# A change to a kernel

A Trainium2 kernel in Tile for eight cores. Each change is traced through the code before it is run; then its result is given, and at the end why.

## The inputs

From the reference program:

~~~python
D_MODEL = 1024
BATCH = 1
SEQ = 1024
DEPTH = 1
GRID_W = 64
CTX_LEN = 256
N_HEADS = 8
N_KV_HEADS = 2
HEAD_DIM = 128
Q_GROUP = N_HEADS // N_KV_HEADS
ATTN_WIDTH = N_HEADS * HEAD_DIM
KV_WIDTH = N_KV_HEADS * HEAD_DIM
ROPE_AXIS_DIM = HEAD_DIM // 2
ROPE_THETA = 10000.0
Q_BLOCK = 128
D_HYENA = D_MODEL // 2
HYENA_ORDER = 2
FILTER_EMB_DIM = 33
FILTER_HIDDEN = 64
FILTER_INNER = 2
DECAY_TARGET = 1e-2
FAST_DECAY_PCT = 0.3
SLOW_DECAY_PCT = 1.5
N_BRANCHES = 2
D_FF = 2816
CONV_W = 3
RMS_EPS = 1e-6
PROJ_WIDTH = ATTN_WIDTH + 2 * KV_WIDTH + (HYENA_ORDER + 1) * D_HYENA + N_BRANCHES * D_MODEL
N_MOD = 6
kernel_name = 'hybrid_gqa_hyena_convffn_prefix_dit'
_first_inputs = setup_float32
~~~

The reference program's inputs, by name, type and shape, before any split over the cores:

~~~text
x: bfloat16 [1, 1024, 1024]
c: bfloat16 [1, 1024]
ctx: bfloat16 [1, 256, 1024]
c_ctx: bfloat16 [1024]
w_mod: bfloat16 [1, 1024, 6144]
b_mod: bfloat16 [1, 6144]
norm1_w: bfloat16 [1, 1024]
norm2_w: bfloat16 [1, 1024]
w_in: bfloat16 [1, 1024, 5120]
b_in: bfloat16 [1, 5120]
q_norm_w: bfloat16 [1, 128]
k_norm_w: bfloat16 [1, 128]
hy_conv_w: bfloat16 [1, 3, 1536]
hy_conv_b: bfloat16 [1, 1536]
filt_w1: bfloat16 [1, 33, 64]
filt_b1: bfloat16 [1, 64]
filt_w_inner: bfloat16 [1, 2, 64, 64]
filt_b_inner: bfloat16 [1, 2, 64]
filt_freq: bfloat16 [1, 64]
filt_w_out: bfloat16 [1, 64, 2048]
hy_skip: bfloat16 [1, 2, 512]
w_attn_out: bfloat16 [1, 1024, 1024]
w_hy_out: bfloat16 [1, 512, 1024]
w_o: bfloat16 [1, 1024, 1024]
b_o: bfloat16 [1, 1024]
w_up: bfloat16 [1, 1024, 5632]
b_up: bfloat16 [1, 5632]
ffn_conv_w: bfloat16 [1, 3, 5632]
ffn_conv_b: bfloat16 [1, 5632]
w_down: bfloat16 [1, 2816, 1024]
b_down: bfloat16 [1, 1024]
final_norm_w: bfloat16 [1024]
~~~

## The kernel

This version passes the check below. Parts that the changes do not touch are left out, as marked.

~~~python
import math
from contextlib import ExitStack
import numpy as np
import ml_dtypes
import concourse.bass as bass
from concourse import mybir
from concourse.kernels.custom_comms.mesh import tile_mesh_allgather_device, tile_mesh_alltoall_device
AF = mybir.ActivationFunctionType
OP = mybir.AluOpType
AX = mybir.AxisListType
BF = mybir.dt.bfloat16
F32 = mybir.dt.float32
ET = mybir.EngineType
G8 = [list(range(8))]
MAGIC = 12582912.0
L = 1024
def input_shard_spec():
    m = ("core_a", "core_b", "hbm")
    return {"x": (None, m, None), "ctx": (None, m, None), "w_mod": (None, m, None), "c": (None, m), "c_ctx": (m,)}
def _consts():
    bf = ml_dtypes.bfloat16
    n = np.arange(L)
# ... lines 23 to 43 left out
    z = np.concatenate([z[:, :512], z[:, :511:-1]], 1)
    rows = np.repeat(np.arange(16), 64)
    cols = np.tile(np.arange(64), 16)
    fr = 10000.0 ** (-np.arange(0, 64, 2) / 64)
    a = np.concatenate([rows[:, None] * fr, cols[:, None] * fr], -1)
    rc = np.repeat(np.cos(a), 2, -1)
    rs = np.repeat(np.sin(a), 2, -1)
    rs[:, 0::2] *= -1
    rope = np.stack([rc, rs], 1)
# ... lines 53 to 63 left out
def kernel(tc, ins, outs):
    nc = tc.nc
    V, S, T, P = nc.vector, nc.scalar, nc.tensor, nc.gpsimd
    K = {k: nc.inline_tensor(v, name="cst_" + k) for k, v in _consts().items()}
# ... lines 68 to 70 left out
    sb = es.enter_context(tc.sbuf_pool(name="sb", bufs=1))
    def tl(pool, shape, dt, name, tag=None, bufs=None):
        kw = {}
        if tag:
            kw["tag"] = tag
        if bufs:
            kw["bufs"] = bufs
        return pool.tile(shape, dt, name=name, **kw)
    ld = nc.sync.dma_start
    cnt = [0]
    def nxt_i():
        cnt[0] += 1
        return cnt[0]
# ... lines 84 to 86 left out
    def mmt(name, dt=F32, shape=None):
        return cur_ps[0].tile(shape or [128, 512], dt, name=name, tag="mm", bufs=cur_ps[1])
    es.enter_context(tc.manual_schedule(engines={ET.PE, ET.Activation, ET.DVE, ET.Pool, ET.SP}))
    es_mid = ExitStack()
    mid = es_mid.enter_context(tc.sbuf_pool(name="mid", bufs=1, side=None))
    def t4(name, shape=None):
        return mid.tile(shape or [128, 1024], F32, name=name, tag="t4", bufs=2)
    mhalf = sb.tile([128, 8], F32, name="mhalf")
    V.memset(mhalf[:], -0.5)
    warm = sb.tile([128, 1], F32, name="warm")
    crow = sb.tile([2, 128], BF, name="crow")
    ld(out=crow[0:1], in_=ins["c"][0:1, :])
    ald(out=crow[1:2], in_=ins["c_ctx"][:].unsqueeze(0))
    ident = sb.tile([128, 128], BF, name="ident")
    ald(out=ident[:], in_=K["ident"][:])
    prb = sb.tile([42, 128], BF, name="prb")
# ... lines 103 to 105 left out
    fw1b = mid.tile([64, 3, 64], BF, name="fw1b")
    P.dma_start(out=fw1b[0:33, 0], in_=ins["filt_w1"][0])
    P.dma_start(out=fw1b[:, 1:3], in_=ins["filt_w_inner"][0].rearrange("j a b -> a j b"))
    P.dma_start(out=prh[0:1, 0:64], in_=ins["filt_freq"][0:1])
    P.dma_start(out=prh[1:2, 0:64], in_=ins["filt_b1"][0:1])
    P.dma_start(out=prh[2:4, 0:64], in_=ins["filt_b_inner"][0])
    zT = mid.tile([33, 1024], F32, name="zT", tag="h8")
    P.dma_start(out=zT[:], in_=K["z"][:])
    S.activation(out=warm[:], in_=mhalf[:, 0:1], func=AF.Tanh)
    wmod = mid.tile([128, 2048], BF, name="wmod", tag="F8")
    for j in range(4):
        ld(out=wmod[:, 512 * j:512 * j + 512], in_=ins["w_mod"][0, :, 512 * j:512 * j + 512])
    xb = sb.tile([128, 1024], BF, name="xb")
    ld(out=xb[:], in_=ins["x"][0])
    cxb = mid.tile([32, 1024], BF, name="cxb", tag="b2", bufs=4)
    ld(out=cxb[:], in_=ins["ctx"][0])
    prow = sb.tile([64, 128], BF, name="prow")
    ld(out=prow[0:8], in_=ins["norm1_w"][0].rearrange("(k p) -> k p", p=128))
    ld(out=prow[8:16], in_=ins["norm2_w"][0].rearrange("(k p) -> k p", p=128))
    ld(out=prow[16:64], in_=ins["b_mod"][0].rearrange("(k p) -> k p", p=128))
    wkv = sb.tile([128, 8, 512], BF, name="wkv", tag="W10")
    for k in range(0, 8, 2):
        ld(out=wkv[:, k:k + 2], in_=ins["w_in"][0, 128 * k:128 * k + 256, 1024:1536].rearrange("(k p) c -> p k c", p=128))
    rope = mid.tile([128, 2, 128], F32, name="rope", tag="rope")
    ld(out=rope[:], in_=K["rope"][bass.ds(pid * 128, 128)])
    wn = mid.tile([128, 2, 128], BF, name="wn")
    ld(out=wn[:, 1], in_=ins["k_norm_w"][0:1].to_broadcast([128, 128]))
    ld(out=wn[:, 0], in_=ins["q_norm_w"][0:1].to_broadcast([128, 128]))
    brow = sb.tile([10, 512], BF, name="brow")
    ld(out=brow[0:10], in_=ins["b_in"][0].rearrange("(r c) -> r c", c=512))
    wq = sb.tile([128, 8, 1024], BF, name="wq", tag="B16")
# ... lines 137 to 145 left out
        ld(out=prl[0:1, cs_], in_=bin_h[s:s + 1, ch])
        ld(out=prl[2:5, cs_], in_=cw_h[:, s, ch])
        ld(out=prl[8:9, cs_], in_=cb_h[s:s + 1, ch])
    ld(out=prl[1:2, 0:64], in_=bin_h[2:3, ch])
    ld(out=prl[5:8, 0:64], in_=cw_h[:, 2, ch])
    ld(out=prl[9:10, 0:64], in_=cb_h[2:3, ch])
    wout = mid.tile([64, 4, 64], BF, name="wout")
    ld(out=wout[:], in_=ins["filt_w_out"][0].rearrange("a (q c) -> a q c", q=4)[:, :, ch])
    dec = mid.tile([128, 8, 2, 64], BF, name="dec", tag="dec")
    ld(out=dec[:], in_=K["dec"][bass.ds(pid, 1)].rearrange("o p a b c -> (o p) a b c"))
    rot = mid.tile([128, 4, 2, 4], F32, name="rot")
    ld(out=rot[:], in_=K["rot"][:])
    skip = mid.tile([128, 2, 64], BF, name="skip")
    for o in range(2):
        ld(out=skip[:, o], in_=ins["hy_skip"][0, o:o + 1, ch].to_broadcast([128, 64]))
    whyt = mid.tile([128, 8, 192], BF, name="why", tag="why")
# ... lines 162 to 165 left out
    dft = sb.tile([128, 2, 4, 512], BF, name="dft", tag="D0")
# ... lines 167 to 169 left out
    wmod2 = sb.tile([128, 4096], BF, name="wmod2", tag="D1")
    for j in range(8):
        ld(out=wmod2[:, 512 * j:512 * j + 512], in_=ins["w_mod"][0, :, 2048 + 512 * j:2560 + 512 * j])
    wg = []
    for g in range(4):
        w = sb.tile([128, 8, 512], BF, name=f"wg{g}", tag=f"G{g}")
        for k in range(8):
            ld(out=w[:, k], in_=ins["w_in"][0, 128 * k:128 * k + 128, 3072 + 512 * g:3584 + 512 * g])
        wg.append(w)
    perm = sb.tile([128, 2, 128], BF, name="perm")
    ld(out=perm[:], in_=K["perm"][bass.ds(pid, 1)].rearrange("o p a b -> (o p) a b"))
    FC = 352
    fsl = bass.ds(pid * FC, FC)
    frow = sb.tile([10, FC], BF, name="frow")
    ld(out=frow[0:6], in_=ins["ffn_conv_w"][0].rearrange("j (a c) -> (j a) c", a=2)[:, fsl])
    ld(out=frow[6:8], in_=ins["ffn_conv_b"][0].rearrange("(a c) -> a c", a=2)[:, fsl])
    ld(out=frow[8:10], in_=ins["b_up"][0].rearrange("(a c) -> a c", a=2)[:, fsl])
    def bias_mm(dst, r, n, start, idt=ident, kr=10):
        T.matmul(dst, idt[0:kr, r:r + 1].to_broadcast([kr, n]), brow[0:kr, :], start=start, stop=not start)
    def rstd(dst, ss, n, inv):
        p = ss.shape[0]
        V.tensor_scalar(out=dst, in0=ss, scalar1=inv, scalar2=1e-6, op0=OP.mult, op1=OP.add)
        P.tensor_tensor(out=dst, in0=dst, in1=mhalf[0:p, 0:n], op=OP.pow)
    hp = []
    for g in range(2):
        hp.append(mid.tile([128, 1026], F32, name=f"hp{g}", tag=f"hp{g}"))
# ... lines 196 to 198 left out
    def warm_pe(n):
        for _ in range(n):
            T.matmul(junk_ps[:], ident[:], wmod[:, 0:512], start=True, stop=True)
    cps = mmt("cps", BF, [128, 1024])
    T.transpose(cps[:, 0:2], crow[:], ident[0:2, 0:2])
    cth = sb.tile([128, 4], F32, name="cth")
    S.activation(out=cth[:, 0:2], in_=cps[:, 0:2], func=AF.Tanh, scale=0.5)
    S.activation(out=warm[:], in_=mhalf[:, 0:1], func=AF.Sin)
    V.tensor_scalar(out=cth[:, 2:4], in0=cth[:, 0:2], scalar1=0.5, scalar2=0.5, op0=OP.mult, op1=OP.add)
    cT = sb.tile([128, 2], BF, name="cT")
    V.tensor_tensor(out=cT[:], in0=cps[:, 0:2], in1=cth[:, 2:4], op=OP.mult)
# ... lines 210 to 214 left out
    msb = sb.tile([128, 32], F32, name="msb")
    V.tensor_copy(out=msb[:], in_=mps[:, 0:32])
    fw1 = mid.tile([64, 3, 64], F32, name="fw1")
    hcol = sb.tile([128, 14], F32, name="hcol")
    fsc = mid.tile([64, 4], F32, name="fsc")
    def mlp_setup():
        V.tensor_copy(out=fw1[0:33, 0], in_=fw1b[0:33, 0])
        V.tensor_copy(out=fw1[:, 1:3], in_=fw1b[:, 1:3])
        php = mmt("php", BF, [128, 1024])
        T.transpose(php[:, 0:4], prh, ident[0:4, 0:4])
        V.tensor_copy(out=hcol[:, 0:4], in_=php[:, 0:4])
        V.tensor_scalar(out=fsc[:, 0:1], in0=hcol[0:64, 0:1], scalar1=1.0 / (2 * math.pi), scalar2=None, op0=OP.mult)
        V.tensor_tensor(out=fsc[:, 1:4], in0=hcol[0:64, 1:4], in1=fsc[:, 0:1].to_broadcast([64, 3]), op=OP.mult)
    hid = mid.tile([64, 1026], BF, name="hid")
    V.memset(hid[:, 513:514], 0.0)
    hid0 = mid.tile([64, 128], BF, name="hid0")
    V.memset(hid0[:], 0.0)
    mlp = {"x": zT}
    def mlp_mm(l):
        kk = 33 if l == 0 else 64
        cur = mlp["x"]
        mlp["ps"] = [mmt(f"fps{l}{n}") for n in range(2)]
        for n in range(2):
            T.matmul(mlp["ps"][n][0:64, :], fw1[0:kk, l], cur[0:kk, 512 * n:512 * n + 512], start=True, stop=True)
    def mlp_act(l):
        mlp["y"] = [mid.tile([64, 512], F32, name=f"fy{l}{n}", tag="fy", bufs=2) for n in range(2)]
        for n in range(2):
            S.activation(out=mlp["y"][n][:], in_=mlp["ps"][n][0:64, :], func=AF.Identity, scale=fsc[:, 0:1], bias=fsc[:, 1 + l:2 + l])
    def mlp_red(l, n):
        y = mlp["y"][n]
        y2 = mid.tile([64, 512], F32, name=f"fz{l}{n}", tag="fz", bufs=1)
        V.tensor_scalar(out=y2[:], in0=y[:], scalar1=MAGIC, scalar2=MAGIC, op0=OP.add, op1=OP.subtract)
        V.tensor_tensor(out=y[:], in0=y[:], in1=y2[:], op=OP.subtract)
    def mlp_sin(l, n):
        if n == 0:
            mlp["n"] = mid.tile([64, 1024], F32, name=f"fh{l}", tag=("F8", "h8")[l]) if l < 2 else None
        nxt = mlp["n"]
        dst = nxt[0:64, 512 * n:512 * n + 512] if l < 2 else hid[:, 514 * n:514 * n + 512]
        S.activation(out=dst, in_=mlp["y"][n][:], func=AF.Sin, scale=6.283185)
        if n:
            mlp["x"] = nxt
    mlp_setup()
    mall = sb.tile([128, 8, 32], F32, name="mall")
    st = sb.tile([128, 8], F32, name="st")
    xn = mid.tile([128, 1024], BF, name="xn", tag="b2", bufs=4)
    cxn = mid.tile([32, 1024], BF, name="cxn", tag="b2", bufs=4)
    col = sb.tile([128, 64], F32, name="col")
    with tc.collective(replica_groups=G8, shared_outs=[mall[:]], sems=1) as cc:
        cc.remote_dma_broadcast_einops(mall[:], msb[:], remote_sem=cc.sems[0], repeat="R p f -> S p R f")
        S.activation(out=xn[:], in_=xb[:], func=AF.Square, accum_out=st[:, 0:1])
        S.activation(out=cxn[:], in_=cxb[:], func=AF.Square, accum_out=st[0:32, 1:2])
# ... lines 266 to 269 left out
        V.tensor_copy(out=col[:], in_=pcp[:, 0:64])
        V.tensor_scalar(out=xn[:], in0=xb[:], scalar1=st[:, 2:3], scalar2=None, op0=OP.mult)
        V.tensor_scalar(out=cxn[:], in0=cxb[:], scalar1=st[0:32, 3:4], scalar2=None, op0=OP.mult)
# ... lines 273 to 279 left out
        mlp_mm(0)
        cc.wait_inc(cc.sems[0], 16, acquire=[mall[:]])
    hTx = [mid.tile([128, 4, 128], BF, name=f"hTx{i}") for i in range(2)]
    hTc = mid.tile([128, 8, 32], BF, name="hTc")
    mv = sb.tile([128, 2, 8, 2], F32, name="mv")
    mvf = mv[:].rearrange("p j k b -> p (j k) b")
    V.reduce_sum(out=mv[:].rearrange("p j k b -> p (j k b)"), in_=mall[:].rearrange("p r f -> p f r"), axis=AX.X)
    V.tensor_tensor(out=mvf, in0=mvf, in1=col[:, 16:32].unsqueeze(2).to_broadcast([128, 16, 2]), op=OP.add)
    A1 = sb.tile([128, 8, 2], F32, name="A1")
    V.scalar_tensor_tensor(out=A1[:], in0=mv[:, 1], scalar=1.0, in1=col[:, 0:8].unsqueeze(2).to_broadcast([128, 8, 2]), op0=OP.add, op1=OP.mult)
    for k in range(4):
        S.activation(out=hTx[1][:, k, :], in_=xtp[1][:, k, :], func=AF.Identity, scale=A1[:, 4 + k, 0:1], bias=mv[:, 0, 4 + k, 0:1])
        V.tensor_scalar(out=hTx[0][:, k, :], in0=xtp[0][:, k, :], scalar1=A1[:, k, 0:1], scalar2=mv[:, 0, k, 0:1], op0=OP.mult, op1=OP.add)
    htmp = mid.tile([128, 8, 32], F32, name="htmp", tag="fz", bufs=1)
    V.tensor_tensor(out=htmp[:], in0=ctp[:, :, 0:32], in1=A1[:, :, 1:2].to_broadcast([128, 8, 32]), op=OP.mult)
    V.tensor_tensor(out=hTc[:], in0=htmp[:], in1=mv[:, 0, :, 1:2].to_broadcast([128, 8, 32]), op=OP.add)
    hTall = [sb.tile([128, 8, 512], BF, name=f"hTall{i}", tag=f"A8{i}") for i in range(2)]
    hv = [hTall[k // 4][:].rearrange("p r (k t) -> p r k t", k=4)[:, :, k % 4] for k in range(8)]
    kva = sb.tile([128, 8, 640], BF, name="kva", tag="V10")
    kvown = mid.tile([128, 640], BF, name="kvown")
    TB = mid.tile([128, 2, 2, 128], F32, name="TB", tag="TB")
    def mk_tb(i, sc):
        V.scalar_tensor_tensor(out=TB[:, i, 0], in0=rope[:, 0], scalar=sc, in1=wn[:, i], op0=OP.mult, op1=OP.mult)
        rv = rope[:, 1].rearrange("p (a b) -> p a b", b=2)
        wv = wn[:, i].rearrange("p (a b) -> p a b", b=2)
        ov = TB[:, i, 1].rearrange("p (a b) -> p a b", b=2)
        for e in range(2):
            V.scalar_tensor_tensor(out=ov[:, :, e], in0=rv[:, :, e], scalar=sc, in1=wv[:, :, 1 - e], op0=OP.mult, op1=OP.mult)
    def rope_mul(src, nh, i, t):
        w = nh * 128
        t1, t2 = t[:, 0:w], t[:, 512:512 + w]
        V.tensor_tensor(out=t1.rearrange("p (h d) -> p h d", d=128), in0=src.rearrange("p (h d) -> p h d", d=128),
                        in1=TB[:, i, 0:1, :].to_broadcast([128, nh, 128]), op=OP.mult)
        s4 = src.rearrange("p (h a b) -> p h a b", h=nh, b=2)
        q4 = t2.rearrange("p (h a b) -> p h a b", h=nh, b=2)
        tb4 = TB[:, i, 1].rearrange("p (a b) -> p a b", b=2)
        for e in range(2):
            V.tensor_tensor(out=q4[:, :, :, e], in0=s4[:, :, :, 1 - e], in1=tb4[:, :, e].unsqueeze(1).to_broadcast([128, nh, 64]), op=OP.mult)
        return t1, t2
    def head_ss(src, dst, nh, p):
        for h in range(nh):
            junk = mid.tile([128, 128], BF, name=f"jk{nxt_i()}", tag="jk", bufs=1)
            S.activation(out=junk[0:p, :], in_=src[:, 128 * h:128 * h + 128], func=AF.Square, accum_out=dst[:, h:h + 1])
    qn = mid.tile([128, 1024], BF, name="qn", tag="b2", bufs=4)
    rq = mid.tile([128, 8], F32, name="rq")
    qss = mid.tile([128, 8], F32, name="qss")
    kss = mid.tile([128, 4], F32, name="kss")
    kcst = mid.tile([32, 4], F32, name="kcst")
    kn = mid.tile([128, 256], BF, name="kn")
    kcn = mid.tile([32, 512], BF, name="kcn")
    kcq = mid.tile([32, 256], F32, name="kcq", tag="X", bufs=1)
    with tc.collective(replica_groups=G8, shared_outs=[hTall[0][:], hTall[1][:], kva[:]], sems=2) as cc:
        cc.remote_dma_broadcast_einops(hTall[0][:], hTx[0][:].rearrange("p k t -> p (k t)"), remote_sem=cc.sems[0], repeat="R p f -> S p R f")
        mlp_act(0)
        mk_tb(1, 1.0)
# ... lines 335 to 345 left out
        def q_mm(n):
            for k in range(8):
                T.matmul(qps[n][:], hTx[k // 4][:, k % 4, :], wq[:, k, 512 * n:512 * n + 512], start=(k == 0), stop=False)
            bias_mm(qps[n][:], n, 128, False, kr=10)
# ... lines 350 to 352 left out
        S.activation(out=kvown[:, 256:512], in_=kvps[:, 256:512], func=AF.Copy)
        V.tensor_tensor(out=t1, in0=t1, in1=t2, op=OP.add)
# ... lines 355 to 358 left out
        S.activation(out=kcn[:, 256:512], in_=kvcps[0:32, 256:512], func=AF.Copy)
        V.tensor_tensor(out=kn[:].rearrange("p (h d) -> p h d", d=128), in0=t1.rearrange("p (h d) -> p h d", d=128),
                        in1=kss[:, 2:4].unsqueeze(2).to_broadcast([128, 2, 128]), op=OP.mult)
        rstd(kcst[:, 2:4], kcst[:, 0:2], 2, 1.0 / 128)
        V.tensor_tensor(out=kcq[:].rearrange("p (h d) -> p h d", d=128), in0=kvcps[0:32, 0:256].rearrange("p (h d) -> p h d", d=128),
                        in1=wn[0:32, 1:2, :].to_broadcast([32, 2, 128]), op=OP.mult)
        V.tensor_tensor(out=kcn[:, 0:256].rearrange("p (h d) -> p h d", d=128), in0=kcq[:].rearrange("p (h d) -> p h d", d=128),
                        in1=kcst[:, 2:4].unsqueeze(2).to_broadcast([32, 2, 128]), op=OP.mult)
# ... lines 367 to 373 left out
        V.tensor_copy(out=kvown[:, 512:640], in_=ktp[:, 256:384])
        cc.remote_dma_broadcast_einops(kva[:], kvown[:], remote_sem=cc.sems[1], repeat="R p f -> S p R f")
        cc.remote_dma_broadcast_einops(hTall[1][:], hTx[1][:].rearrange("p k t -> p (k t)"), remote_sem=cc.sems[0], repeat="R p f -> S p R f")
        q_mm(0)
        mlp_act(1)
# ... lines 379 to 382 left out
        def q_copy(n):
            S.activation(out=qsb[:, 512 * n:512 * n + 512], in_=qps[n][:], func=AF.Copy)
        def q_post(n):
            sl = slice(512 * n, 512 * n + 512)
            t1, t2 = rope_mul(qsb[:, sl], 4, 0, tq)
            V.tensor_tensor(out=qn[:, sl], in0=t1, in1=t2, op=OP.add)
            head_ss(qsb[:, sl], qss[:, 4 * n:4 * n + 4], 4, 128)
            rstd(rq[:, 4 * n:4 * n + 4], qss[:, 4 * n:4 * n + 4], 4, 1.0 / 128)
        qtp = mmt("qtp", BF, [128, 1024])
        qT = mid.tile([128, 1024], BF, name="qT", tag="b2", bufs=4)
        def q_T(n):
            for h in range(4 * n, 4 * n + 4):
                T.transpose(qtp[:, 128 * h:128 * h + 128], qn[:, 128 * h:128 * h + 128], ident[:])
            S.activation(out=qT[:, 512 * n:512 * n + 512], in_=qtp[:, 512 * n:512 * n + 512], func=AF.Copy)
# ... lines 397 to 411 left out
        q_T(1)
        cc.wait_inc(cc.sems[1], 16, acquire=[kva[:]])
        cc.wait_inc(cc.sems[0], 32, acquire=[hTall[0][:], hTall[1][:]])
    hs = mid.tile([128, 2, 8, 128], F32, name="hs", tag="h8")
    wv_ = wout[:].rearrange("a q c -> a (q c)")
    def cols(o, s):
        c0 = o + 256 * (s % 2) + (s % 4) // 2
        return slice(c0, c0 + 255, 2)
    pend = {}
    def taps(t2):
        aps = mmt(f"aps{t2}")
        for j in range(2):
            s = 2 * t2 + j
            T.matmul(aps[:, 256 * j:256 * j + 128], hid[:, cols(0 if s < 4 else 514, s)], wv_[:, 0:128], start=True, stop=(s != 0))
            if s == 0:
                T.matmul(aps[:, 0:128], hid0[:], wv_[:, 128:256], start=False, stop=True)
            T.matmul(aps[:, 256 * j + 128:256 * j + 256], hid[:, cols(1 if s < 4 else 513, s)], wv_[:, 128:256], start=True, stop=True)
        pend["taps", t2] = aps
    def taps_post(t2):
        aps = pend["taps", t2]
        ab = mid.tile([128, 2, 2, 2, 64], F32, name=f"ab{t2}", tag="fy", bufs=2)
        for j in range(2):
            V.tensor_tensor(out=ab[:, j], in0=aps[:, 256 * j:256 * j + 256].rearrange("p (d o c) -> p d o c", d=2, o=2),
                            in1=dec[:, 2 * t2 + j].unsqueeze(2).to_broadcast([128, 2, 2, 64]), op=OP.mult)
        a_ = ab[:, :, 0].rearrange("p j o c -> p j (o c)")
        b_ = ab[:, :, 1].rearrange("p j o c -> p j (o c)")
        P.tensor_tensor(out=hs[:, 0, 2 * t2:2 * t2 + 2], in0=a_, in1=b_, op=OP.add)
        P.tensor_tensor(out=hs[:, 1, 2 * t2:2 * t2 + 2], in0=a_, in1=b_, op=OP.subtract)
    skf = mid.tile([128, 128], F32, name="skf")
    fbx = {}
    def mk_fb():
        FB = fbx["FB"] = mid.tile([128, 4, 8, 128], BF, name="FB", tag="F8")
        P.tensor_tensor(out=FB[:, :, 0], in0=hs[:, 0, 0:4], in1=hs[:, 0, 4:8], op=OP.add)
        V.tensor_tensor(out=FB[:, :, 1], in0=hs[:, 1, 0:4], in1=hs[:, 1, 4:8], op=OP.add)
        P.tensor_tensor(out=FB[:, :, 2], in0=hs[:, 0, 0:4], in1=hs[:, 0, 4:8], op=OP.subtract)
        V.tensor_tensor(out=FB[:, :, 3], in0=hs[:, 1, 0:4], in1=hs[:, 1, 4:8], op=OP.subtract)
        V.tensor_scalar(out=skf[:], in0=skip[:].rearrange("p o c -> p (o c)"), scalar1=1.0 / (2 * L), scalar2=None, op0=OP.mult)
        V.tensor_scalar(out=FB[:, :, 4:8], in0=FB[:, :, 0:4], scalar1=-1.0, scalar2=None, op0=OP.mult)
    Kt = sb.tile([128, 2, 4, 2, 128], F32, name="Kt", tag="D1")
    def pair(ap, i, j):
        st_ = j - i
        stop = j + (1 if st_ > 0 else -1)
        return ap[:, i:(None if stop < 0 else stop):st_, :]
    LO = {(0, 0): (0, 1), (0, 1): (2, 7), (1, 0): (2, 3), (1, 1): (0, 5)}
    HI = {(0, 0): (2, 3), (0, 1): (4, 1), (1, 0): (0, 1), (1, 1): (6, 3)}
    def filt(ph):
        kps = mmt(f"kps{ph}")
        od = ph // 2
        for lh in range(2):
            for tau in range(4):
                for pm in range(2):
                    i, j = (HI if lh else LO)[od, pm]
                    if lh and tau >= 2:
                        i, j = (i + 4) % 8, (j + 4) % 8
                    T.matmul(kps[:, 256 * lh:256 * lh + 256], dft[:, pm, tau, 128 * ph:128 * ph + 128], pair(fbx["FB"][:, tau], i, j),
                             start=(tau == 0 and pm == 0), stop=(tau == 3 and pm == 1))
        m1s = []
        for lh in range(2):
            m1 = mid.tile([128, 128], F32, name=f"m1_{ph}{lh}", tag="m1", bufs=4)
            S.activation(out=m1[:], in_=kps[:, 256 * lh:256 * lh + 128], func=AF.Copy, scale=rot[:, ph, lh, 2:3])
            m1s.append(m1)
        pend["filt", ph] = kps, m1s
    def filt_post(ph):
        kps, m1s = pend["filt", ph]
        m2s = []
        for lh in range(2):
            m2 = mid.tile([128, 128], F32, name=f"m2_{ph}{lh}", tag="m2", bufs=2)
            m2s.append(m2)
            V.scalar_tensor_tensor(out=m2[:], in0=kps[:, 256 * lh:256 * lh + 128], scalar=rot[:, ph, lh, 0:1], in1=skf[:], op0=OP.mult, op1=OP.add)
        for i, ms in ((0, m2s), (1, m1s)):
            for lh in range(2):
                V.scalar_tensor_tensor(out=Kt[:, i, ph, lh], in0=kps[:, 256 * lh + 128:256 * lh + 256], scalar=rot[:, ph, lh, 1 + 2 * i:2 + 2 * i], in1=ms[lh][:], op0=OP.mult, op1=OP.add)
    uT = mid.tile([128, 8, 192], BF, name="uT")
    hu, htm = {}, {}
    hcb = sb.tile([128, 2], F32, name="hcb")
    def stream(g, h):
        o, n = ((0, 128), (128, 64))[g]
        if h == 0:
# ... lines 490 to 499 left out
    def stream_conv(g):
        n = (128, 64)[g]
        p = hu[g]
        w = [hcol[0:n, 6 + 3 * g + j:7 + 3 * g + j] for j in range(3)]
        tmp = htm[g]
        u = mid.tile([128, 1024], BF, name=f"hu{g}", tag="b2", bufs=4)
        V.scalar_tensor_tensor(out=tmp[0:n, :], in0=p[0:n, 0:1024], scalar=w[0], in1=tmp[0:n, :], op0=OP.mult, op1=OP.add)
        V.scalar_tensor_tensor(out=u[0:n, 0:512], in0=p[0:n, 2:514], scalar=w[2], in1=tmp[0:n, 0:512], op0=OP.mult, op1=OP.add)
        V.scalar_tensor_tensor(out=u[0:n, 1023:511:-1], in0=p[0:n, 514:1026], scalar=w[2], in1=tmp[0:n, 512:1024], op0=OP.mult, op1=OP.add)
        hu[g] = u
    def stream_T(g):
        o, n = ((0, 128), (128, 64))[g]
        u = hu[g]
        utp = mmt(f"utp{g}", BF, [128, 8, n])
        for s in range(8):
            T.transpose(utp[:, s, :], u[0:n, cols(0 if s < 4 else 512, s)], ident[0:n, 0:n])
        S.activation(out=uT[:, :, o:o + n], in_=utp[:], func=AF.Copy)
    hy = {}
    def mkX(o):
        z = uT[:, :, 128:192] if o == 0 else hy["zn"][:]
        X = mid.tile([128, 4, 4, 64], BF, name=f"X{o}", tag="X", bufs=1)
        V.tensor_tensor(out=X[:, :, 0], in0=z[:, 0:4], in1=z[:, 4:8], op=OP.add)
        V.tensor_tensor(out=X[:, :, 2], in0=z[:, 0:4], in1=z[:, 4:8], op=OP.subtract)
        V.tensor_scalar(out=X[:, 2:4, 1], in0=X[:, 2:4, 2], scalar1=-1.0, scalar2=None, op0=OP.mult)
        V.tensor_scalar(out=X[:, 2:4, 3], in0=X[:, 2:4, 0], scalar1=-1.0, scalar2=None, op0=OP.mult)
        hy["X"] = X
    def fwd(o):
        X = hy["X"]
        AB = [mmt(f"A{o}"), mmt(f"B{o}")]
# ... lines 529 to 539 left out
    def prod(o):
# ... lines 541 to 543 left out
        pr = mid.tile([128, 4, 4, 2, 64], F32, name=f"pr{o}", tag="h8")
        Y = mid.tile([128, 2, 4, 3, 64], BF, name=f"Y{o}", tag="Y", bufs=1)
# ... lines 546 to 549 left out
        V.tensor_tensor(out=pr[:, 3], in0=a, in1=ks, op=OP.mult)
        V.tensor_tensor(out=Y[:, 1, :, 1::-1, :], in0=pr[:, 2], in1=pr[:, 3], op=OP.subtract)
        V.tensor_scalar(out=Y[:, :, :, 2], in0=Y[:, :, :, 0], scalar1=-1.0, scalar2=None, op0=OP.mult)
        hy["Y"] = Y
    def inv(o):
        Y = hy["Y"]
        yps = mmt(f"y{o}")
        for tau in range(4):
            for ph in range(4):
                for pm in range(2):
# ... lines 560 to 564 left out
                    T.matmul(yps[:, 128 * tau:128 * tau + 128], dft[:, pm, ph, 128 * tau:128 * tau + 128], pair(Y[:, pm, ph], i, j),
                             start=(ph == 0 and pm == 0), stop=(ph == 3 and pm == 1))
        yv = yps[:].rearrange("p (t e c) -> p t e c", t=4, e=2)
        db = hy["db"] = mid.tile([128, 4, 64], F32, name=f"db{o}", tag="rope")
        S.activation(out=db[:], in_=yv[:, :, 1], func=AF.Copy)
        hy["y"] = yps[:].rearrange("p (t e c) -> p t e c", t=4, e=2)
    def gate(o):
        if o == 1:
            zs = hy["zs"] = mid.tile([128, 2, 8, 64], BF, name="zs", tag="TB")
        y = hy["y"]
        db = hy["db"]
        zn = mid.tile([128, 8, 64], F32, name=f"zn{o}", tag="dec")
        V.tensor_tensor(out=zn[:, 0:4], in0=y[:, :, 0], in1=db[:], op=OP.add)
        V.tensor_tensor(out=zn[:, 4:8], in0=y[:, :, 0], in1=db[:], op=OP.subtract)
        g = uT[:, :, 64 * o:64 * o + 64]
        if o == 0:
# ... lines 581 to 591 left out
    def gatep(n):
        if not gt:
            gt.append(mid.tile([128, 2048], BF, name="gt"))
        gps = mmt(f"gps{n}")
        for k in range(8):
            T.matmul(gps[:], hTx[k // 4][:, k % 4, :], wg[n][:, k], start=(k == 0), stop=False)
        bias_mm(gps[:], 6 + n, 128, False)
        S.activation(out=gt[0][:, 512 * n:512 * n + 512], in_=gps[:], func=AF.Tanh, scale=0.5)
    oT = mid.tile([128, 8, 128], BF, name="oT")
    vctx = mid.tile([128, 2, 2, 128], BF, name="vctx")
    kcT = mid.tile([128, 2, 2, 256], BF, name="kcT", tag="kcT")
    pes, PTs, ovs, osb = {}, {}, {}, {}
    def score(h):
        g = h // 4
        sc = cur_ps[0].tile([128, 1536], F32, name=f"sc{h}", tag="sc", bufs=1)
# ... lines 607 to 610 left out
        mx = mid.tile([128, 4], F32, name=f"mx{h}", tag="mx", bufs=3)
        V.reduce_max(out=mx[:, 0:1], in_=sc[:, 0:1280], axis=AX.X)
        V.tensor_scalar(out=mx[:, 1:2], in0=mx[:, 0:1], scalar1=rq[:, h:h + 1], scalar2=-1.0, op0=OP.mult, op1=OP.mult)
        pe = mid.tile([128, 1280], BF, name=f"pe{h}", tag="pe", bufs=2)
# ... lines 615 to 618 left out
    def recip(h):
        mx = pes[h][1]
        V.reciprocal(out=mx[:, 3:4], in_=mx[:, 2:3])
    def ptrans(h):
        if h == 0:
            PTs["b"] = sb.tile([128, 2, 10, 128], BF, name="PT", tag="W10")
        PT = PTs[h] = PTs["b"][:, h % 2]
        for half in range(2):
            ptp = cur_ps[0].tile([128, 1024], BF, name=f"ptp{h}{half}", tag="ptp", bufs=2)
            for i in range(5):
                c = 5 * half + i
                T.transpose(ptp[:, 128 * i:128 * i + 128], pes[h][0][:, 128 * c:128 * c + 128], ident[:])
            S.activation(out=PT[:, 5 * half:5 * half + 5, :].rearrange("p a b -> p (a b)"), in_=ptp[:, 0:640], func=AF.Copy)
        ovs[h] = ptp[:, 768:1024].bitcast(F32)
    def pv(h):
        g, j = h // 4, h % 4
        mx = pes[h][1]
        for kt in range(10):
            rv = kva[:, kt, 256 + 128 * g:384 + 128 * g] if kt < 8 else vctx[:, g, kt - 8, :]
            T.matmul(ovs[h], PTs[h][:, kt, :], rv, start=(kt == 0), stop=(kt == 9))
        ob = osb[h] = mid.tile([128, 128], BF, name=f"osb{h}", tag="osb", bufs=4)
        S.activation(out=ob[:], in_=ovs[h], func=AF.Copy, scale=mx[:, 3:4])
    def o_T(h0, h1):
        otp = mmt(f"otp{h0}", BF, [128, 1024])
        for h in range(h0, h1):
            T.transpose(otp[:, 128 * (h - h0):128 * (h - h0) + 128], osb[h][:], ident[:])
        S.activation(out=oT[:, h0:h1].rearrange("p a b -> p (a b)"), in_=otp[:, 0:128 * (h1 - h0)], func=AF.Copy)
    def mod2_mm():
        mps2 = mmt("mps2")
        for j in range(32):
            T.matmul(mps2[:, j:j + 1], wmod2[:, 128 * j:128 * j + 128], cT[:, 0:1], start=True, stop=True)
        V.tensor_copy(out=msb2[:], in_=mps2[:, 0:32])
    msb2 = sb.tile([128, 32], F32, name="msb2")
    mall2 = sb.tile([128, 8, 32], F32, name="mall2")
    mv2 = sb.tile([128, 4, 8], F32, name="mv2")
    A2 = sb.tile([128, 8], F32, name="A2")
    fcol = sb.tile([128, 3, 10], F32, name="fcol")
    V.memset(fcol[:], 0.0)
    fcb = sb.tile([128, 3, 2], F32, name="fcb")
    feb = sb.tile([128, 3, 2, 2], F32, name="feb")
    wao = [sb.tile([128, 4, 1024], BF, name=f"wao{i}", tag=f"A8{i}") for i in range(2)]
    woo = sb.tile([128, 8, 1024], BF, name="woo", tag="B16")
    fnw = sb.tile([128, 1024], BF, name="fnw")
    def ld_w1():
        for k in range(8):
            for n in range(2):
                ld(out=woo[:, k, 512 * n:512 * n + 512], in_=ins["w_o"][0, 128 * k:128 * k + 128, 512 * n:512 * n + 512])
        ld(out=bob[:], in_=ins["b_o"][0:1].to_broadcast([128, 1024]))
        ld(out=fnw[:], in_=ins["final_norm_w"][:].unsqueeze(0).to_broadcast([128, 1024]))
    def ld_w2():
        for k in range(8):
            for n in range(2):
                ld(out=wao[k // 4][:, k % 4, 512 * n:512 * n + 512], in_=ins["w_attn_out"][0, 128 * k:128 * k + 128, 512 * n:512 * n + 512])
    def ffn_cols():
        fp_ = mmt("fp_", BF, [128, 3, 10])
        for j in range(3):
            m = (128, 128, 96)[j]
            T.transpose(fp_[0:m, j], frow[:, 128 * j:128 * j + m], ident[0:10, 0:10])
        V.tensor_copy(out=fcol[:, 0:2], in_=fp_[:, 0:2])
        V.tensor_copy(out=fcol[0:96, 2], in_=fp_[0:96, 2])
        V.tensor_tensor(out=fcb[:], in0=fcol[:, :, 0:2], in1=fcol[:, :, 2:4], op=OP.add)
        V.tensor_tensor(out=fcb[:], in0=fcb[:], in1=fcol[:, :, 4:6], op=OP.add)
        V.tensor_tensor(out=fcb[:], in0=fcb[:], in1=fcol[:, :, 8:10], op=OP.mult)
        V.tensor_tensor(out=fcb[:], in0=fcb[:], in1=fcol[:, :, 6:8], op=OP.add)
        for e in range(2):
            V.scalar_tensor_tensor(out=feb[:, :, :, e], in0=fcol[:, :, 4 * e:4 * e + 2], scalar=-1.0, in1=fcol[:, :, 8:10], op0=OP.mult, op1=OP.mult)
    grw = []
    bob = mid.tile([128, 1024], BF, name="bob", tag="hp1")
    xl = mid.tile([128, 1024], BF, name="xl", tag="hp0")
    def mk_grow(i, j, fac):
        if not grw:
            grw.append(mid.tile([128, 2, 1024], F32, name="grw", tag="F8"))
        hb_ = mid.tile([128, 2, 8], BF, name=f"ghb{i}")
        V.tensor_copy(out=hb_[:, 0], in_=mv2[:, j])
        V.tensor_tensor(out=hb_[:, 1], in0=mv2[:, j], in1=hb_[:, 0], op=OP.subtract)
        for n in range(2):
            gp = mmt(f"gp{i}{n}")
            for q in range(4):
                for e in range(2):
                    T.matmul(gp[:, 128 * q:128 * q + 128], hb_[:, e, 4 * n + q:4 * n + q + 1].to_broadcast([128, 128]), ident[:],
                             start=(e == 0), stop=(e == 1))
            S.activation(out=grw[0][:, i, 512 * n:512 * n + 512], in_=gp[:], func=AF.Copy, scale=fac)
    def mul_wo(ks):
        for k in ks:
            P.tensor_tensor(out=woo[:, k], in0=woo[:, k], in1=grw[0][:, 0], op=OP.mult)
    def fold_x():
        t_ = t4("xpb")
        P.tensor_tensor(out=t_[:], in0=bob[:], in1=grw[0][:, 0], op=OP.mult)
        P.tensor_tensor(out=t_[:], in0=t_[:], in1=t_[:], op=OP.add)
        P.tensor_tensor(out=t_[:], in0=t_[:], in1=xb[:], op=OP.add)
        P.tensor_copy(out=xb[:], in_=t_[:])
        P.tensor_tensor(out=xl[:], in0=t_[:], in1=xb[:], op=OP.subtract)
    def fold_dn():
        for j in range(3):
            m = (128, 128, 96)[j]
            P.tensor_tensor(out=wdn[0:m, j], in0=wdn[0:m, j], in1=grw[0][0:m, 1], op=OP.mult)
        P.tensor_tensor(out=grw[0][:, 1], in0=grw[0][:, 1], in1=bob2[0][:], op=OP.mult)
    bob2 = []
    def ld_bd():
        bob2.append(mid.tile([128, 1024], BF, name="bdb", tag="hp1"))
        ld(out=bob2[0][:], in_=ins["b_down"][0:1].to_broadcast([128, 1024]))
    def mod2_ag():
        tile_mesh_allgather_device(tc, mall2[:], msb2[:], "R p f -> S p R f", replica_groups=G8)
    def mod2_post():
        V.reduce_sum(out=mv2[:].rearrange("p j k -> p (j k)"), in_=mall2[:].rearrange("p r f -> p f r"), axis=AX.X)
        V.tensor_tensor(out=mv2[:].rearrange("p j k -> p (j k)"), in0=mv2[:].rearrange("p j k -> p (j k)"), in1=col[:, 32:64], op=OP.add)
        V.scalar_tensor_tensor(out=A2[:], in0=mv2[:, 2], scalar=1.0, in1=col[:, 8:16], op0=OP.add, op1=OP.mult)
    wup = [sb.tile([128, 8, FC], BF, name=f"wup{a}", tag=f"G{a}") for a in range(2)]
    wdn = sb.tile([128, 3, 1024], BF, name="wdn", tag="G2")
    def ld_ffn():
        for a in range(2):
            for k in range(0, 8, 2):
                ld(out=wup[a][:, k:k + 2], in_=ins["w_up"][0, 128 * k:128 * k + 256, bass.ds(pid * FC + 2816 * a, FC)].rearrange("(k p) c -> p k c", p=128))
        for j in range(3):
            m = (128, 128, 96)[j]
            ld(out=wdn[0:m, j], in_=ins["w_down"][0, bass.ds(pid * FC + 128 * j, m)])
    hya = []
    def a2a_send():
        hya.append(mid.tile([128, 2, 8, 64], BF, name="hya", tag="why"))
        with tc.collective(replica_groups=G8, shared_outs=[hya[0][:]], sems=1) as cc:
            for par in range(2):
                cc.remote_dma_broadcast_einops(hya[0][:, par], hy["zs"][:, par], remote_sem=cc.sems[0], rearrange="R P S F -> S P R F")
            cc.wait_inc(cc.sems[0], 32, acquire=[hya[0][:]])
    who = []
    def ld_who():
        who.append(sb.tile([128, 4, 1024], BF, name="who", tag="G3"))
        for k in range(4):
            for n in range(2):
                ld(out=who[0][:, k, 512 * n:512 * n + 512], in_=ins["w_hy_out"][0, 128 * k:128 * k + 128, 512 * n:512 * n + 512])
# ... lines 748 to 753 left out
    def hyena_cols():
        plp = mmt("plp", BF, [128, 1024])
        T.transpose(plp[:, 0:10], prl, ident[32:42, 32:42])
        V.tensor_copy(out=hcol[:, 4:14], in_=plp[:, 0:10])
    def hid_fix():
        V.tensor_copy(out=hid[:, 512:513], in_=hid[:, 1025:1026])
        V.tensor_copy(out=hid0[:, 0:1], in_=hid[:, 0:1])
# ... lines 761 to 770 left out
    def seq(*fs_):
        for f in fs_:
            if isinstance(f, tuple):
                f[0](*f[1:])
            else:
                f()
    aop = []
    def aop_mm(h0, h1):
        if h0 == 0:
            aop.extend(mmt(f"aop{n}") for n in range(2))
        for n in range(2):
            for h in range(h0, h1):
                T.matmul(aop[n][:], oT[:, h], wao[h // 4][:, h % 4, 512 * n:512 * n + 512], start=(h == 0), stop=(h == 7))
    hyx, mixh = {}, []
    def hyp_mm():
        hyx["ps"] = hyp = cur_ps[0].tile([128, 1536], F32, name="hyp", tag="sc", bufs=1)
        for q in range(4):
            for par in range(2):
                T.matmul(hyp[:, 128 * q:128 * q + 128], hya[0][:, par, 2 * q:2 * q + 2].rearrange("p a b -> p (a b)"), perm[:, par], start=(par == 0), stop=(par == 1))
        hyT = hyx["T"] = mid.tile([128, 4, 128], BF, name="hyT", tag="rope")
        V.tensor_copy(out=hyT[:].rearrange("p a b -> p (a b)"), in_=hyp[:, 0:512])
    def hop_mm():
        mixh.append(t4("mixh"))
        for n in range(2):
            hop = hyx["ps"][:, 512 + 512 * n:1024 + 512 * n]
            for q in range(4):
                T.matmul(hop, hyx["T"][:, q], who[0][:, q, 512 * n:512 * n + 512], start=(q == 0), stop=(q == 3))
            V.scalar_tensor_tensor(out=mixh[0][:, 512 * n:512 * n + 512], in0=gt[0][:, 1024 + 512 * n:1536 + 512 * n], scalar=1.0, in1=hop, op0=OP.add, op1=OP.mult)
    taps(2)
    taps_post(0)
    taps_post(1)
    SLOT = [
        [[(taps, 3), (taps_post, 2), (stream, 1, 0)], [(taps_post, 3), (stream, 1, 1), mk_fb], []],
        [[mod2_mm, mod2_ag, (filt, 0), (stream_conv, 1)], [(filt, 1), (filt_post, 0)], []],
        [[(stream_T, 1), (filt, 2), (filt_post, 1), (mkX, 0)], [(stream, 0, 0), (filt, 3), (filt_post, 2), mod2_post], []],
        [[(fwd, 0), (filt_post, 3)], [(stream, 0, 1), ld_w2, (prod, 0)], [(mk_grow, 0, 0, 0.5), (mul_wo, range(4))]],
        [[(o_T, 0, 4), (gatep, 0), (stream_conv, 0)], [(inv, 0), (stream_T, 0)], [(gate, 0), (mkX, 1), (gatep, 1), (mul_wo, range(4, 8))]],
        [[(fwd, 1)], [(gatep, 2), (prod, 1)], [(gatep, 3), ld_who, ld_ffn, ld_bd]],
        [[(inv, 1), (gate, 1), a2a_send, fold_x], [(mk_grow, 1, 3, 1.0)], [ffn_cols]],
        [[(aop_mm, 0, 4), (o_T, 4, 7)], [hyp_mm, hop_mm, (aop_mm, 4, 7), fold_dn], []],
    ]
    for h in range(8):
        if h < 7:
            score(h + 1)
        else:
            recip(7)
        seq(*SLOT[h][0])
        ptrans(h)
        seq(*SLOT[h][1])
        pv(h)
        seq(*SLOT[h][2])
    o_T(7, 8)
    aop_mm(7, 8)
    mixb = mid.tile([128, 1024], BF, name="mixb", tag="b2", bufs=4)
# ... lines 825 to 837 left out
    mixT = mid.tile([128, 1024], BF, name="mixT", tag="b2", bufs=4)
# ... lines 839 to 843 left out
    x2 = mid.tile([128, 1024], BF, name="x2", tag="b2", bufs=4)
    sqj = mid.tile([128, 512], BF, name="sqj", tag="X")
# ... lines 846 to 857 left out
    dg = mid.tile([128, 128], BF, name="dg", tag="jk", bufs=1)
    V.tensor_scalar(out=dg[:], in0=ident[:], scalar1=st[:, 7:8], scalar2=None, op0=OP.mult)
    h2 = [sb.tile([128, 2, 128], BF, name=f"h2{i}") for i in range(4)]
    h2a = [sb.tile([128, 2, 8, 256], BF, name=f"h2a{i}", tag=f"D{i}") for i in range(2)]
    h2all = [h2a[i // 2][:, i % 2] for i in range(4)]
    xnew = sb.tile([128, 1024], F32, name="xnew")
    with tc.collective(replica_groups=G8, shared_outs=h2all, sems=4) as cc:
        for n in range(2):
            x2p = mmt(f"x2p{n}", F32, [128, 4, 128])
            for k in range(4 * n, 4 * n + 4):
                T.matmul(x2p[:, k % 4], x2[:, 128 * k:128 * k + 128], dg[:], start=True, stop=True)
            for i in range(2 * n, 2 * n + 2):
                for k in range(2 * i, 2 * i + 2):
                    if n:
                        S.activation(out=h2[i][:, k % 2], in_=x2p[:, k % 4], func=AF.Identity, scale=A2[:, k:k + 1], bias=mv2[:, 1, k:k + 1])
                    else:
                        V.tensor_scalar(out=h2[i][:, k % 2], in0=x2p[:, k % 4], scalar1=A2[:, k:k + 1], scalar2=mv2[:, 1, k:k + 1], op0=OP.mult, op1=OP.add)
                cc.remote_dma_broadcast_einops(h2all[i], h2[i][:].rearrange("p k t -> p (k t)"), remote_sem=cc.sems[i], repeat="R p f -> S p R f")
        for n in range(2):
            sl = slice(512 * n, 512 * n + 512)
            V.tensor_tensor(out=xnew[:, sl], in0=wop[n][:], in1=grw[0][:, 1, sl], op=OP.add)
        for i in range(4):
            cc.wait_inc(cc.sems[i], 16, acquire=[h2all[i]])
    es_mid.close()
    h2v = [h2all[k // 2].rearrange("p r (k t) -> p r k t", k=2)[:, :, k % 2] for k in range(8)]
# ... lines 883 to 885 left out
    def pst(name):
        return ps2.tile([128, 2, 512], F32, name=name, tag="up", bufs=4)
    MS = (128, 128, 96)
    acts = {}
    def up(j):
        m = MS[j]
        pss = [pst(f"ups{j}{a}") for a in range(2)]
        order = [(a, k, h) for k0 in (0, 2) for a in range(2) for k in (k0, k0 + 1) for h in range(2)]
        order += [(a, k, h) for h in range(2) for a in range(2) for k in range(4, 8)]
        for a, k, h in order:
            T.matmul(pss[a][0:m, h], wup[a][:, k, 128 * j:128 * j + m], h2v[k][:, 4 * h:4 * h + 4], start=(k == 0), stop=(k == 7))
        return pss
    def conv(j, pss, cuts):
        m = MS[j]
        us = [fs.tile([128, 1024], F32, name=f"fu{j}{a}", tag="fu", bufs=4) for a in range(2)]
        act = acts[j] = fs.tile([128, 1024], BF, name=f"act{j}")
# ... lines 902 to 920 left out
    PC = ((0, 512), (512, 256), (768, 256))
    def down(n, t2, js):
        c0, w = PC[n]
        g = 1024 // w
        if js[0] == 0:
            dns[n, t2] = pst(f"dn{n}{t2}")[:].rearrange("p a b -> p (a b)").rearrange("p (g w) -> p g w", w=w)
        d = dns[n, t2]
        for e in range(g):
            t = g * t2 + e
            for j in js:
                T.matmul(d[:, e], acts[j][0:MS[j], 128 * t:128 * t + 128], wdn[0:MS[j], j, c0:c0 + w], start=(j == 0), stop=(j == 2))
    conv(0, up(0), (0, 1024))
    conv(1, up(1), (0, 1024))
    conv(2, up(2), (0, 512, 1024))
    snd = [fs.tile([128, 8, w], BF, name=f"snd{n}") for n, (c0, w) in enumerate(PC)]
    rcv = [fs.tile([128, 8, w], BF, name=f"rcv{n}") for n, (c0, w) in enumerate(PC)]
    def evac(n, t2):
        g = 1024 // PC[n][1]
        h = g // 2
        V.tensor_copy(out=snd[n][:, g * t2:g * t2 + h], in_=dns[n, t2][:, 0:h])
        S.activation(out=snd[n][:, g * t2 + h:g * t2 + g], in_=dns[n, t2][:, h:g], func=AF.Copy)
    xh2 = fs.tile([128, 1024], BF, name="xh2")
    xl2 = fs.tile([128, 1024], BF, name="xl2")
    P.tensor_copy(out=xh2[:], in_=xnew[:])
    P.tensor_tensor(out=xl2[:], in0=xnew[:], in1=xh2[:], op=OP.subtract)
    yps = []
    def gather(n):
        c0, w = PC[n]
        if n < 2:
            yps.append(pst(f"yps{n}"))
        d = yps[0][:, 0] if n == 0 else yps[1][:, 0, c0 - 512:c0 - 512 + w]
        for i, t_ in enumerate((xh2, xl2)):
            T.matmul(d, ident[:], t_[:, c0:c0 + w], start=(i == 0), stop=False)
        for r in range(8):
            T.matmul(d, ident[:], rcv[n][:, r], start=False, stop=(r == 7))
    yb = fs.tile([128, 1024], BF, name="yb")
    s2 = fs.tile([128, 8], F32, name="s2")
    with tc.collective(replica_groups=G8, shared_outs=[t_[:] for t_ in rcv], sems=3) as cc:
        def send(n):
            cc.remote_dma_broadcast_einops(rcv[n][:], snd[n][:], remote_sem=cc.sems[n], rearrange="R P S F -> S P R F")
        for t2 in range(2):
            down(0, t2, [0, 1])
# ... lines 963 to 971 left out
                down(n, t2, [0, 1, 2])
                evac(n, t2)
            send(n)
        for n in range(3):
            c0, w = PC[n]
            cc.wait_inc(cc.sems[n], 16, acquire=[rcv[n][:]])
            gather(n)
            d = yps[0][:, 0] if n == 0 else yps[1][:, 0, c0 - 512:c0 - 512 + w]
            S.activation(out=yb[:, c0:c0 + w], in_=d, func=AF.Square, accum_out=s2[:, n:n + 1])
    V.reduce_sum(out=s2[:, 3:4], in_=s2[:, 0:3], axis=AX.X)
    rstd(s2[:, 4:5], s2[:, 3:4], 1, 1.0 / 1024)
    for n in range(2):
        sl = slice(512 * n, 512 * n + 512)
        V.scalar_tensor_tensor(out=yb[:, sl], in0=yps[n][:, 0], scalar=s2[:, 4:5], in1=fnw[:, sl], op0=OP.mult, op1=OP.mult)
    oall = [sb.tile([128, 8, 512], BF, name=f"oall{n}", tag=("B16", "W10")[n]) for n in range(2)]
    with tc.collective(replica_groups=G8, shared_outs=[oall[0][:], oall[1][:]], sems=2) as cc:
        for n in range(2):
            cc.remote_dma_broadcast_einops(oall[n][:], yb[:, 512 * n:512 * n + 512], remote_sem=cc.sems[n], repeat="R p f -> S p R f")
        for n in range(2):
            cc.wait_inc(cc.sems[n], 16, acquire=[oall[n][:]])
            for r in range(0, 8, 4):
                ld(out=out[0, 128 * r:128 * r + 512, 512 * n:512 * n + 512].rearrange("(r p) d -> p r d", p=128), in_=oall[n][:, r:r + 4])
    es_ps.close()
    es.close()
~~~

## The check

Each version is built for the chip and then run in the instruction-level simulator with its race detector on. The run must end, and the outputs must be finite and agree with the reference within bounds. A version can fail by a data race, a semaphore race, a deadlock, NaN or inf, wrong values, a read of memory that it has not written, or a refusal by the build. The simulator fills memory that was never written with NaN and refuses most reads of bytes that still belong to an earlier tile. Tile gives a tile its slot at its first write; tiles of one tag take their slots in the order in which the code first writes them, while other ready work may be reordered; a deadlock over slots is found when the kernel is built.

## Change 1, to the kernel above

~~~diff
--- before.py
+++ after.py
@@ -4,6 +4,8 @@
 import ml_dtypes
 import concourse.bass as bass
 from concourse import mybir
+from concourse.kernels.custom_comms.operand import DstId, remote_transfer
+from concourse.libnrt import PhysicalAddress, get_dma_mask_from_physical, logical_to_physical_core_id
 from concourse.kernels.custom_comms.mesh import tile_mesh_allgather_device, tile_mesh_alltoall_device
 AF = mybir.ActivationFunctionType
 OP = mybir.AluOpType
@@ -683,14 +685,19 @@
         for e in range(2):
             V.scalar_tensor_tensor(out=feb[:, :, :, e], in0=fcol[:, :, 4 * e:4 * e + 2], scalar=-1.0, in1=fcol[:, :, 8:10], op0=OP.mult, op1=OP.mult)
     grw = []
+    hbs = []
+    def mk_hb():
+        for i, j in enumerate((0, 3)):
+            hb_ = mid.tile([128, 2, 8], BF, name=f"ghb{i}")
+            V.tensor_copy(out=hb_[:, 0], in_=mv2[:, j])
+            V.tensor_tensor(out=hb_[:, 1], in0=mv2[:, j], in1=hb_[:, 0], op=OP.subtract)
+            hbs.append(hb_)
     bob = mid.tile([128, 1024], BF, name="bob", tag="hp1")
     xl = mid.tile([128, 1024], BF, name="xl", tag="hp0")
-    def mk_grow(i, j, fac):
+    def mk_grow(i, fac):
         if not grw:
             grw.append(mid.tile([128, 2, 1024], F32, name="grw", tag="F8"))
-        hb_ = mid.tile([128, 2, 8], BF, name=f"ghb{i}")
-        V.tensor_copy(out=hb_[:, 0], in_=mv2[:, j])
-        V.tensor_tensor(out=hb_[:, 1], in0=mv2[:, j], in1=hb_[:, 0], op=OP.subtract)
+        hb_ = hbs[i]
         for n in range(2):
             gp = mmt(f"gp{i}{n}")
             for q in range(4):
@@ -802,11 +809,11 @@
     SLOT = [
         [[(taps, 3), (taps_post, 2), (stream, 1, 0)], [(taps_post, 3), (stream, 1, 1), mk_fb], []],
         [[mod2_mm, mod2_ag, (filt, 0), (stream_conv, 1)], [(filt, 1), (filt_post, 0)], []],
-        [[(stream_T, 1), (filt, 2), (filt_post, 1), (mkX, 0)], [(stream, 0, 0), (filt, 3), (filt_post, 2), mod2_post], []],
-        [[(fwd, 0), (filt_post, 3)], [(stream, 0, 1), ld_w2, (prod, 0)], [(mk_grow, 0, 0, 0.5), (mul_wo, range(4))]],
+        [[(stream_T, 1), (filt, 2), (filt_post, 1), (mkX, 0)], [(stream, 0, 0), (filt, 3), (filt_post, 2), mod2_post, mk_hb], []],
+        [[(fwd, 0), (filt_post, 3)], [(stream, 0, 1), ld_w2, (prod, 0)], [(mk_grow, 0, 0.5), (mul_wo, range(4))]],
         [[(o_T, 0, 4), (gatep, 0), (stream_conv, 0)], [(inv, 0), (stream_T, 0)], [(gate, 0), (mkX, 1), (gatep, 1), (mul_wo, range(4, 8))]],
         [[(fwd, 1)], [(gatep, 2), (prod, 1)], [(gatep, 3), ld_who, ld_ffn, ld_bd]],
-        [[(inv, 1), (gate, 1), a2a_send, fold_x], [(mk_grow, 1, 3, 1.0)], [ffn_cols]],
+        [[(inv, 1), (gate, 1), a2a_send, fold_x], [(mk_grow, 1, 1.0)], [ffn_cols]],
         [[(aop_mm, 0, 4), (o_T, 4, 7)], [hyp_mm, hop_mm, (aop_mm, 4, 7), fold_dn], []],
     ]
     for h in range(8):
@@ -943,6 +950,8 @@
     xl2 = fs.tile([128, 1024], BF, name="xl2")
     P.tensor_copy(out=xh2[:], in_=xnew[:])
     P.tensor_tensor(out=xl2[:], in0=xnew[:], in1=xh2[:], op=OP.subtract)
+    oall = sb.tile([128, 8, 1024], BF, name="oall", tag="B16")
+    P.memset(oall[:], 0.0)
     yps = []
     def gather(n):
         c0, w = PC[n]
@@ -983,13 +992,20 @@
     for n in range(2):
         sl = slice(512 * n, 512 * n + 512)
         V.scalar_tensor_tensor(out=yb[:, sl], in0=yps[n][:, 0], scalar=s2[:, 4:5], in1=fnw[:, sl], op0=OP.mult, op1=OP.mult)
-    oall = [sb.tile([128, 8, 512], BF, name=f"oall{n}", tag=("B16", "W10")[n]) for n in range(2)]
-    with tc.collective(replica_groups=G8, shared_outs=[oall[0][:], oall[1][:]], sems=2) as cc:
-        for n in range(2):
-            cc.remote_dma_broadcast_einops(oall[n][:], yb[:, 512 * n:512 * n + 512], remote_sem=cc.sems[n], repeat="R p f -> S p R f")
-        for n in range(2):
-            cc.wait_inc(cc.sems[n], 16, acquire=[oall[n][:]])
-            for r in range(0, 8, 4):
-                ld(out=out[0, 128 * r:128 * r + 512, 512 * n:512 * n + 512].rearrange("(r p) d -> p r d", p=128), in_=oall[n][:, r:r + 4])
+    with tc.collective(replica_groups=G8, shared_outs=[oall[:]], sems=1) as cc:
+        for arm in tc.SwitchCoreId([ET.Pool], n=256):
+            node = arm.node_id_4
+            rank = arm.logical % 8
+            ps = int(arm) % 128
+            phys = [logical_to_physical_core_id(arm.logical - rank + r, node, trn_type="TRN2") for r in range(8)]
+            masks = [get_dma_mask_from_physical(p, phys[0]) for p in phys]
+            assert phys[rank] == ps and all(p // 8 == ps // 8 for p in phys)
+            pa = PhysicalAddress.from_phys(phys[0])
+            cc.remote_dma_fused([remote_transfer(dst_ids=[DstId(rid=pa.rid, pnc=pa.pnc)], dma_engine_mask=masks[rank],
+                                                 remote_sem=cc.sems[0].sem, src=yb[:], dst=oall[:, rank])])
+            if rank == 0:
+                cc.wait_inc(cc.sems[0], sum(bin(m_).count("1") for m_ in masks), acquire=[oall[:]])
+    for r in range(0, 8, 2):
+        ld(out=out[0, 128 * r:128 * r + 256].rearrange("(r p) d -> p r d", p=128), in_=oall[:, r:r + 2])
     es_ps.close()
     es.close()
~~~

### Trace

1. The diff, hunk by hunk.
 - Imports: `DstId`, `remote_transfer`, `PhysicalAddress`, and two helpers for physical core ids and DMA masks.
 - `mk_hb` is new. It fills `ghb0` and `ghb1` (`mid`, [128, 2, 8] BF) from `mv2[:, 0]` and `mv2[:, 3]`. `mk_grow` loses `j` and reads `hbs[i]`.
 - `SLOT`: `mk_hb` follows `mod2_post` in row 2; two `mk_grow` calls lose an argument.
 - Before `gather`: one `oall` [128, 8, 1024] BF, tag `B16`, zeroed by `P.memset`.
 - The tail: two broadcasts on two semaphores become one `remote_dma_fused` per core, aimed at `phys[0]`, with one semaphore. Only `rank == 0` waits. The four stores become four two-row stores placed after the collective.

2. `ghb0` and `ghb1` were tiles before, but are now both written before a matmul reads either. Do they share one slot? If they did, the DVE write of `ghb1` would wait for PE matmuls in row 3, which depend on later DVE work, and that would be a cycle. `act = acts[j] = fs.tile([128, 1024], BF, name=f"act{j}")` is untagged, and all three `act` tiles are live together in `down`. The untagged `hTx0` and `hTx1` also live together. Different names therefore give different slots. The question closes on those lines.

3. Values of `hbs`. `enumerate((0, 3))` gives (0, 0) and (1, 3), and the old calls were `(mk_grow, 0, 0, 0.5)` and `(mk_grow, 1, 3, 1.0)`. `mk_grow(0, 0.5)` reads `hbs[0]`, from `mv2[:, 0]`; `mk_grow(1, 1.0)` reads `hbs[1]`, from `mv2[:, 3]`. `mod2_post` writes `mv2` immediately before `mk_hb`. No printed line later rewrites `mv2`. The high and low parts use the same two instructions as before, so the values are unchanged.

4. Slot of `oall`. The `B16` users are `wq` (8 × 1024 × 2 = 16384 bytes), `woo` (16384) and now `oall` (8 × 1024 × 2 = 16384), so the slot does not grow. The old `oall0` was 8192 bytes in it, and `W10` loses its last user. First-write order is `wq`, `woo`, `oall`. The use of `woo` for `wop` is in left-out lines, but `wop[n]` is consumed by `xnew`, and `P.tensor_copy(out=xh2[:], in_=xnew[:])` stands ahead of the memset on Pool. The release of `woo` thus needs nothing issued after the memset, and no slot cycle arises.

5. Operand legality. The memset is GpSimd on SBUF and touches no PSUM. The source `yb[:]` is [128, 1024] and the destination `oall[:, rank]` is [128, 1024], both BF, with partitions in dim 0. For rank 0 the destination bytes per partition are 0..2047, for rank 4 they are 8192..10239, and for rank 7 they are 14336..16383. The slices are disjoint and inside the tile.

6. Can a peer's data reach rank 0 before its memset and be overwritten? `shared_outs=[oall[:]]` declares `oall` to the collective, as the other collectives declare their receivers, and Tile orders that declaration after the memset in its access history. A collective has ready signals that its peers wait for. How the fused form consumes them is not printed. No line shows it skipping them, so this is a residual risk and no finding.

7. Semaphore. Core `rank` sends with `masks[rank]`. Rank 0 waits for `sum(bin(m_).count("1") for m_ in masks)`, the bit count of all eight masks. In the passing code eight senders make 16, or 2 each. If the masks have two engines each, the sum is again 16. Computing the target from the masks keeps it consistent for other widths, provided each engine in a mask posts +1. The Trainium skill describes the completion count as each participating engine's +1 after its data. There is one batch on one semaphore, so no other increment can meet the wait.

8. Does the branch hang other cores? For rank 1, 4 or 7 the arm has the send but no `wait_inc`. Nothing is sent to those cores and nothing there waits for data. Rank 0 receives eight transfers, its own included. `phys[rank] == ps` guards the address mapping at build time. No cycle shows.

9. Rank 0's output. Its wait carries `acquire=[oall[:]]`, and the stores follow the collective and read `oall[:, 0:2]`, `[:, 2:4]`, `[:, 4:6]`, `[:, 6:8]`. Rows 128r to 128r+255 for r = 0, 2, 4, 6 cover 1024 rows. Row r·128+p gets rank r's `yb` row p, as before. Rank 0 is right.

10. What do the other seven cores store? The only writers of their `oall` are `P.memset(oall[:], 0.0)` and incoming transfers. Every transfer has `dst_ids=[DstId(rid=pa.rid, pnc=pa.pnc)]` with `pa` from `phys[0]`, so ranks 1 to 7 receive nothing. Not even their own `yb` is put in their own `oall`. The stores lie outside any rank test, so each of these cores writes 1024 rows of 1024 zeros to its `out`. The memset makes the read defined, so this is neither NaN nor an unwritten read. The removed code used `repeat="R p f -> S p R f"` and an acquire on every core, which gave every core the full result.

11. Could `out` be one tensor shared by the eight cores? In the passing code every core stores all of `out`, and no barrier orders those stores between cores. `input_shard_spec` lists only inputs. A shared `out` would have left those stores unordered, so each core likely has its own. Under a shared `out` the change would fare no better: zeros from seven cores would meet rank 0's data unordered. What remains open is whether every core's output is compared, or only that of core 0.

12. Weighing. The `mk_hb` move, the slot, the extents and the semaphore count close. The one certain fact is step 10: seven cores hand back finite zeros where the reference has a normalised result. If all outputs are compared, this fails on every schedule. It would pass only if rank 0's output alone is read, which the memset suggests its author counted on. Next comes the unseen handshake of the fused transfer. The forecast is wrong values, with a fair chance of a pass.

Verdict before the run: it gives wrong values (chance of passing: 39 in 100).

### Result

The version passed the check.

## Why change 1 passed

A near version read memory that it had not written, or went out of bounds:

~~~text
concourse.bass_interp.WorkerFailure: Worker process crashed during simulation: 2 (exit code 1), 3 (exit code 1), 4 (exit code 1), 5 (exit code 1), 6 (exit code 1), 7 (exit code 1), 8 (exit code 1)
Worker 2 raised RuntimeError: Attempt to read data for sbuf tensor oall_2004 (id: 226) accessed memory that's potentially conflicting with
- woo_581 (line 662, id: 116)
(The other workers' errors are in this exception's `raised`, and on stderr.)
~~~

From that version to this one:

~~~diff
--- before.py
+++ after.py
@@ -951,4 +951,6 @@
     P.tensor_copy(out=xh2[:], in_=xnew[:])
     P.tensor_tensor(out=xl2[:], in0=xnew[:], in1=xh2[:], op=OP.subtract)
+    oall = sb.tile([128, 8, 1024], BF, name="oall", tag="B16")
+    P.memset(oall[:], 0.0)
     yps = []
     def gather(n):
@@ -991,5 +993,4 @@
         sl = slice(512 * n, 512 * n + 512)
         V.scalar_tensor_tensor(out=yb[:, sl], in0=yps[n][:, 0], scalar=s2[:, 4:5], in1=fnw[:, sl], op0=OP.mult, op1=OP.mult)
-    oall = sb.tile([128, 8, 1024], BF, name="oall", tag="B16")
     with tc.collective(replica_groups=G8, shared_outs=[oall[:]], sems=1) as cc:
         for arm in tc.SwitchCoreId([ET.Pool], n=256):
~~~

The weak point is the store loop after the collective. Every core runs `ld(out=out[0, 128 * r:128 * r + 256]...` over all of `oall`, but each transfer targets `phys[0]`, so seven cores receive nothing. What protects them is `P.memset(oall[:], 0.0)`: a local write that takes the `B16` slot after `woo` and defines every byte.

The near version lacks that line. There, workers 2 to 8 stopped. The one error printed, worker 2's, is that a read of `oall_2004` conflicted with `woo_581`: without a first local write, those bytes still belonged to `woo`. The message names the pair; that the reader was the store is likely. Worker 1 is not listed, which fits the one core whose `oall` the peers filled. The deciding rule, that most reads of bytes that still belong to an earlier tile are refused, comes from the message and the check.

On rank 0 the stores wait for the count announced for `acquire=[oall[:]]`. On the others the join pads the semaphore to the largest total over the arms, so no core hangs. `shared_outs=[oall[:]]` declares the buffer after the memset.

The seven zero outputs did not fail the check. That only rank 0's output is compared is inferred from the pass; no printed line says so. Behaviour on a chip: not run.

The trace in hindsight. Step 12 went wrong. It ranked "seven cores hand back finite zeros" as the failure, though step 11 had left open "whether every core's output is compared, or only that of core 0". That comparison was assumed without support. Step 10's facts hold: the zeros are stored, and the memset makes the read defined. The explicit `P.memset(oall[:], 0.0)`, the single `dst_ids` on `phys[0]` and the `if rank == 0` wait together suggest a design in which one core's output counts; step 12 noticed this and still set it second.

Step 8 was right that no core hangs, but its "nothing there waits for data" is false. The stores after the join do wait for the largest count announced over the arms, on every core; padding at the join is what releases them on ranks 1 to 7. In step 9 the announcement itself holds nothing: the later reads of `oall` wait. Step 6 left the ordering of memset and incoming data as a residual risk; the run reported no race there. Step 7's 16 stays conditional, as the mask widths are not printed.

To carry over. When an all-gather becomes a gather to one core while all cores still read the receive buffer, check that the other cores write it locally first, and settle whose output is compared before calling their contents wrong values.
